# A change to a kernel

A Trainium2 kernel in raw Bass. Each change is traced through the code before it is run; then its result is given, and at the end why.

## The inputs

From the reference program:

~~~python
D_MODEL = 1024
BATCH = 1
SEQ = 128
DEPTH = 2
DEC_BATCH = 1
DEC_SEQ = 1024
PAST_LEN = 128
GRID_W = 64
N_MIXERS = 2
EXPAND = 2
D_INNER = EXPAND * D_MODEL
N_HEADS = 8
HEAD_DIM = D_INNER // (2 * N_HEADS)
V_DIM = 2 * HEAD_DIM
AXIS_DIM = HEAD_DIM // 2
ROPE_BASE = 10000.0
N_FOURIER_GROUPS = 8
FOURIER_GROUP_DIM = D_INNER // N_FOURIER_GROUPS
N_FOURIER_LAYERS = (DEPTH + 1) // 2
N_ATTN_LAYERS = DEPTH // 2
Q_BLOCK = 128
EPS = 1e-6
LAMBDA_STD = 0.1
kernel_name = 'hybrid_fnet_diffattn_dit_step'
_drawn_inputs = setup_inputs
def setup_inputs(seed: int = 0) -> dict:
    key = jax.random.key(seed)
    ks = jax.random.split(key, 19)
    nrm = jax.random.normal
    f32 = jnp.float32
    return {
        'x_prompt': nrm(ks[0], (BATCH, SEQ, D_MODEL), f32),
        'x_sample': nrm(ks[1], (DEC_BATCH, DEC_SEQ, D_MODEL), f32),
        'cache_k': nrm(ks[2], (DEC_BATCH, N_ATTN_LAYERS, PAST_LEN, N_HEADS, 2 * HEAD_DIM), f32),
        'cache_v': nrm(ks[3], (DEC_BATCH, N_ATTN_LAYERS, PAST_LEN, N_HEADS, V_DIM), f32),
        'c': nrm(ks[4], (DEC_BATCH, D_MODEL), f32),
        'c_ctx': nrm(ks[5], (D_MODEL,), f32),
        'norm_g': 1.0 + 0.01 * nrm(ks[6], (DEPTH, D_MODEL), f32),
        'w_ada': 0.5 * D_MODEL ** -0.5 * nrm(ks[7], (DEPTH, D_MODEL, 3 * D_MODEL), f32),
        'b_ada': 0.01 * nrm(ks[8], (DEPTH, 3 * D_MODEL), f32),
        'w_in_fourier': D_MODEL ** -0.5 * nrm(ks[9], (N_FOURIER_LAYERS, D_MODEL, 2 * D_INNER), f32),
        'w_out_fourier': D_INNER ** -0.5 * nrm(ks[10], (N_FOURIER_LAYERS, D_INNER, D_MODEL), f32),
        'w_in_attn': D_MODEL ** -0.5 * nrm(ks[11], (N_ATTN_LAYERS, D_MODEL, 4 * D_INNER), f32),
        'w_out_attn': D_INNER ** -0.5 * nrm(ks[12], (N_ATTN_LAYERS, D_INNER, D_MODEL), f32),
        'lam_q1': LAMBDA_STD * nrm(ks[13], (N_ATTN_LAYERS, HEAD_DIM), f32),
        'lam_k1': LAMBDA_STD * nrm(ks[14], (N_ATTN_LAYERS, HEAD_DIM), f32),
        'lam_q2': LAMBDA_STD * nrm(ks[15], (N_ATTN_LAYERS, HEAD_DIM), f32),
        'lam_k2': LAMBDA_STD * nrm(ks[16], (N_ATTN_LAYERS, HEAD_DIM), f32),
        'subln_g': 1.0 + 0.01 * nrm(ks[17], (N_ATTN_LAYERS, V_DIM), f32),
        'final_norm_g': 1.0 + 0.01 * nrm(ks[18], (D_MODEL,), f32),
    }
def setup_inputs(seed=0):
    import zlib
    import numpy as np
    out = dict(_drawn_inputs(seed))
    spreads = {}
    factors = {'cache_k': 7.531,
     'cache_v': 6.55,
     'norm_g': 5.907,
     'b_ada': 4.032,
     'lam_q1': 64.0,
     'lam_k1': 64.0,
     'lam_q2': 7.231,
     'lam_k2': 7.907,
     'subln_g': 63.831,
     'final_norm_g': 32.638}
    for name, (base, spread) in spreads.items():
        noise = np.random.default_rng([zlib.crc32(name.encode()), seed]).standard_normal(out[name].shape)
        drawn = base * np.exp(spread * noise) if base else spread * noise
        out[name] = __import__('jax').numpy.asarray(drawn.astype(out[name].dtype))
    for name, factor in factors.items():
        out[name] = (out[name] * factor).astype(out[name].dtype)
    return out
~~~

## The kernel

This version passes the check below. Parts that the changes do not touch are left out, as marked.

~~~python
import math
from contextlib import ExitStack
import numpy as np
import concourse.bass as bass
from concourse import mybir
F32 = mybir.dt.float32
F32R = mybir.dt.float32r
ALU = mybir.AluOpType
ACT = mybir.ActivationFunctionType
AX = mybir.AxisListType
P = 128
D = 1024
DT = D // P
NS = 1024
NP = 128
T = NS + NP
CH = 384
NCH = T // CH
TT = T // P
H = 8
E = 2048
ET = E // P
UC = 256
# ... lines 24 to 28 left out
SLOTS = 578
SPEC = 580
# ... lines 31 to 35 left out
BANK = 512
def split3(ap):
    return ap.rearrange("p (a b) -> p a b", a=NCH)
def passes(w_hi, w_lo, x_hi, x_lo):
    return ((w_hi, x_hi), (w_hi, x_lo), (w_lo, x_hi))
# ... lines 41 to 45 left out
        for semaphore in self.semaphores:
            nc.gpsimd.sem_clear(semaphore)
        for semaphore in self.cleared:
            nc.release_semaphore(semaphore)
        self.semaphores, self.cleared = [], self.semaphores
class InverseRms:
    def __init__(self, sh, sem, ps, name, first, stop, sum_bank, banks):
        self.sh, self.ps, self.first, self.stop, self.sum_bank, self.banks = sh, ps, first, stop, sum_bank, banks
# ... lines 54 to 62 left out
    def turns(self, pe):
        pe.wait_ge(self.inverted, 1)
        for t in range(self.first, self.stop):
            bank, at = self.banks[(t - self.first) // NCH], t % NCH
# ... lines 67 to 74 left out
        for k, bank in enumerate(self.banks):
# ... lines 76 to 81 left out
class HeadTiles:
    def __init__(self, nc, sh, q_d, k_d, past_k, v_d, past_v, g_d, y_d):
# ... lines 84 to 86 left out
        for s in range(2):
            for what, size, into in (("q", NS, self.q), ("k", KEYS, self.k)):
                pair = []
# ... lines 90 to 93 left out
        self.end = at
# ... lines 95 to 110 left out
class ProjectTiles:
# ... lines 112 to 123 left out
        self.w = [[tile(f"w{s}_{part}", [P, DT, UC], offset + 8192 * k) for k, part in enumerate(("hi", "lo"))]
                  for s, offset in enumerate((139264, 49152))]
# ... lines 126 to 138 left out
    def load_x(self, eng, x_src, c):
        tok = slice(c * CH, (c + 1) * CH)
        into = self.x_late[:, :, :] if c == NCH - 1 else self.x[:, :, tok]
# ... lines 142 to 179 left out
class FoldTiles:
# ... lines 181 to 185 left out
    def rows(self, k):
        d, odd = k % DT, k // DT
        return self.x[:, d, SLOTS * odd:SLOTS * (odd + 1)]
    def load_w(self, eng, w_u, j, q, d):
        eng.dma_start(self.w_raw[:, j % 3].rearrange("p a b -> p (a b)"), w_u[q, d]).then_inc(self.raw_in[j % 3], 16)
def modulated_gate(nc, sh, fold, x_in, cond, w_ada, b_ada, norm_g, lam_in, subln, final_g, ident, w_src, g_d, w_u):
    with ExitStack() as ctx:
        def at(name, shape, offset, dt=F32):
            return nc.alloc_sbuf_tensor_at(f"g_{name}", shape, dt, offset=sh.base + offset)
        def sem(name):
            return sh.own(nc.alloc_semaphore(f"g_{name}"))
        wada0 = at("wada0", [P, DT, 2 * D], 0)
        sq = at("sq", [P, 2, T], 65536)
        rows = at("rows", [2, 2 * D], 74752)
# ... lines 200 to 210 left out
        first = sh.ss[:, 0:2 * 514].rearrange("p (a b) -> p a b", b=514)
        rest = at("rest", [P, 2, SLOTS - 512], 149024)
        weighed = at("weighed", [P, 2, 2 * D], 189376)
        NQ = 2 * D // BANK
        ps = ctx.enter_context(nc.psum_tensor("g_ps", [P, 8, BANK], F32))
# ... lines 216 to 415 left out
        def _(dve):
# ... lines 417 to 487 left out
            def step(op):
# ... lines 489 to 492 left out
            def fold_tile(d):
# ... lines 494 to 497 left out
                for odd, (sign, other) in enumerate(signs):
                    one, late = first[:, odd, :], rest[:, odd, :]
# ... lines 500 to 508 left out
                for odd, (sign, other) in enumerate(signs):
                    two = fold.rows(DT * odd + d)
# ... lines 511 to 540 left out
def project(nc, sh, tiles, x_src, x_stored, rope, out, kept_d, past, ahead, heads):
# ... lines 542 to 560 left out
    with ExitStack() as ctx:
        def at(name, shape, offset, dt=F32):
            return nc.alloc_sbuf_tensor_at(f"p1_{name}", shape, dt, offset=sh.base + offset)
        def sem(name):
            return sh.own(nc.alloc_semaphore(f"p1_{name}"))
# ... lines 566 to 569 left out
        turned = at("turned", [P, 2, T], 67584)
# ... lines 571 to 591 left out
        ps = ctx.enter_context(nc.psum_tensor("p1_ps", [P, 8, BANK], F32))
# ... lines 593 to 602 left out
        inverse_rms = InverseRms(sh, sem, ps, "last", 2 * NCH, TT, 3, (7,))
        for semaphore in x_stored:
# ... lines 605 to 628 left out
            sem(f"own_{n}") for n in ("hi", "lo", "multiplied", "squared", "logged", "rooted", "factor", "scaled",
                                      "back", "gated"))
# ... lines 631 to 633 left out
        def near(n):
            return made_x[n % 2][:, 0, :]
        def far(n):
# ... lines 637 to 640 left out
        def _(sp):
# ... lines 642 to 647 left out
            def store_turned(n):
                name = "qk"[n // H]
                for b in range(2):
                    sp.wait_ge(cut_hi_done, 2 * n + b + 1)
                    for c in range(2):
                        rows = slice(64 * c, 64 * c + 64)
# ... lines 654 to 656 left out
                for b in range(2):
                    sp.wait_ge(cut_lo_done, 2 * n + b + 1)
                    for c in range(2):
                        rows = slice(64 * c, 64 * c + 64)
# ... lines 661 to 712 left out
            for j in range(H):
                p, i = j % 2, j // 2
                last = j >= H - 2
# ... lines 716 to 749 left out
        def _(pe):
# ... lines 751 to 833 left out
            def own_attention(n, at, drained_ahead):
                s = n % 2
                if at == 0:
# ... lines 837 to 839 left out
                    for half in range(2):
                        for j, (a, x) in enumerate(passes(*(part[:, s, half, :] for part in own_qk[0]),
                                                          *(part[:, s, half, :] for part in own_qk[1]))):
                            mm = pe.matmul(ps[:, SCORE, half * P:(half + 1) * P], a, x, start=(j == 0), stop=(j == 2),
                                           skip_group_check=True)
# ... lines 845 to 1014 left out
        def _(dve):
# ... lines 1016 to 1045 left out
            def sums(n):
# ... lines 1047 to 1052 left out
                dve.tensor_tensor(s_sum[:, 1], s_sum[:, 0], block_of(n, 0, 0), ALU.subtract).then_inc(s_summed, 1)
                dve.tensor_tensor(s_sum[:, 2], block_of(n, 0, 0), block_of(n, 1, 0), ALU.subtract).then_inc(s_summed, 1)
                dve.wait_ge(s_summed, 4 * (n - 1) + 2)
                dve.tensor_tensor(s_sum[:, 3], block_of(n, 0, 1), s_sum[:, 1], ALU.subtract).then_inc(s_summed, 1)
            def sums_lo(n, pair):
                dve.wait_ge(s_summed, 4 * n)
                dve.wait_ge(s_hi_done, s_ready(n, pair))
                both = slice(2 * pair, 2 * pair + 2)
                dve.tensor_tensor(s_lo[:, both], s_sum[:, both], s_hi[:, both].bitcast(F32), ALU.subtract).then_inc(s_lo_done, 1)
            def add(n, event, into, bank, to, ready):
                dve.wait_ge(proj_done, made(n, ready))
                dve.tensor_tensor(into, ps[:, bank, 0:CH], to, ALU.add).then_inc(combined, 1)
            def sine(n):
# ... lines 1066 to 1073 left out
                dve.scalar_tensor_tensor(turned[:, :, 0:NS], made_x[n % 2][:, :, 0:NS], SCALE if n < H else 1.0,
                                         cs[:, 1:2, 0:NS].to_broadcast([P, 2, NS]), ALU.mult, ALU.mult).then_inc(sined, 1)
            def cosine(n):
                dve.wait_ge(sined, n + 1)
                dve.scalar_tensor_tensor(made_x[n % 2][:], made_x[n % 2][:], SCALE if n < H else 1.0,
                                         cs[:, 0:1, :].to_broadcast([P, 2, T]), ALU.mult, ALU.mult).then_inc(cosined, 1)
            def rotate(n):
                dve.wait_ge(cosined, n + 1)
                for b in range(2):
                    x = made_x[n % 2][:, b, 0:NS]
                    dve.tensor_tensor(x, x, turned[:, 1 - b, 0:NS], ALU.add if b else ALU.subtract).then_inc(rotated, 1)
            def turned_lo(n, b):
                dve.wait_ge(rotated, 2 * n + 2)
                dve.wait_ge(cut_hi_done, 2 * n + b + 1)
                dve.tensor_tensor(cut_lo[:, b, :], made_x[n % 2][:, b, :], cut_hi[:, b, :].bitcast(F32),
                                  ALU.subtract).then_inc(cut_lo_done, 1)
            def scale(n):
                for b in range(2):
# ... lines 1092 to 1094 left out
                    dve.tensor_scalar(x, x, out["scale"][:, b:b + 1], None, ALU.mult).then_inc(scaled, 1)
            def past_split(c):
                dve.wait_ge(past_hi_done, c + 1)
                dve.tensor_tensor(past_lo[:, :], past_raw[:, :], past_hi[:, :].bitcast(F32), ALU.subtract).then_inc(past_lo_done, 1)
# ... lines 1099 to 1114 left out
            for n in range(1, UNITS):
# ... lines 1116 to 1119 left out
                add(n, "second", near(n)[:, chunk(1)], Z2, near(n)[:, chunk(0)], "sixth")
# ... lines 1121 to 1124 left out
                dve.wait_ge(combined, summed(n, "second"))
                add(n, "third", far(n)[:, chunk(0)], Z4, near(n)[:, chunk(1)], "seventh")
# ... lines 1127 to 1130 left out
                dve.tensor_tensor(far(n)[:, chunk(1)], far(n)[:, chunk(1)], far(n)[:, chunk(0)], ALU.add).then_inc(combined, 1)
# ... lines 1132 to 1134 left out
                add(n, "far_near", far(n)[:, chunk(0)], Z4, near(n)[:, chunk(1)], "far_near")
# ... lines 1136 to 1140 left out
                add(n, "near_far", near(n)[:, chunk(1)], Z3, near(n)[:, chunk(1)], "near_far")
# ... lines 1142 to 1147 left out
            for half in range(2):
                tiles.split_lo(dve, UNITS, 1, v_ready(0) - 1 + half, rows=slice(4 * half, 4 * half + 4))
            scale(UNITS - 1)
            def own_attention(n, at):
# ... lines 1152 to 1156 left out
                if at == 3:
# ... lines 1158 to 1160 left out
                    dve.tensor_scalar(own_ratio[:, :], own_lsum[:, 0:1], own_linv[:, 1:2], sh.neg_lam[:, 0:1],
                                      ALU.mult, ALU.mult).then_inc(own_weighed, 1)
                    dve.wait_ge(own_weighed, n + 1)
                    dve.scalar_tensor_tensor(own_e[:, 0, :], own_e[:, 1, :], own_ratio[:, 0:1], own_e[:, 0, :],
                                             ALU.mult, ALU.add).then_inc(own_combined, 1)
                if at == 5:
                    dve.wait_ge(own_hi, n + 1)
                    dve.tensor_tensor(own_at_lo[:, :], ps[:, TURN, 0:P], own_at_hi[:, :].bitcast(F32),
                                      ALU.subtract).then_inc(own_lo, 1)
                if at == 6:
                    dve.wait_ge(own_rooted, n + 1)
                    dve.tensor_tensor(own_ofac[:, :], own_orstd[:, :], own_linv[:, 0:1], ALU.mult).then_inc(own_factor, 1)
                if at == 8:
# ... lines 1174 to 1177 left out
                    dve.tensor_tensor(own_y[:, s], ps[:, SCORE, UC:2 * UC].rearrange("p (a b) -> p a b", a=2), own_g[:, s],
                                      ALU.mult).then_inc(own_gated, 1)
            for j in range(H):
                p = j % 2
                def next_lo():
                    n = UNITS + j + 1
                    dve.wait_ge(w_hi_done, v_ready(j + 1))
                    dve.tensor_tensor(tiles.w[1 - p][1][:].rearrange("p d c -> p (d c)"), tiles.w_raw[:, n % 2, :],
                                      tiles.w[1 - p][0][:].rearrange("p d c -> p (d c)").bitcast(F32), ALU.subtract).then_inc(w_lo_done, 1)
                for at, t in enumerate(ORDER):
# ... lines 1188 to 1190 left out
                    dve.tensor_tensor(v_lo[:, t, :], ps[:, 4 * p + at % 3, 0:UC], v_hi[:, t, :].bitcast(F32),
                                      ALU.subtract).then_inc(drained[p], 1)
                    own_attention(j, at)
def fourier_mix(nc, sh, fold, w_u, w_ny, g_d, y_d, dft_tok, dft_chan, ahead):
    with ExitStack() as ctx:
# ... lines 1196 to 1204 left out
        def sem(name):
            return sh.own(nc.alloc_semaphore(f"f_{name}"))
        TILE5 = 5
# ... lines 1208 to 1219 left out
        for q in range(2):
            for name, into in (("u_hi", u_hi), ("u_lo", u_lo)):
                tile, offset = own(f"{name}{q}", [P, 2, TILE5, QUAD], F32R)
                into.append(tile)
# ... lines 1224 to 1227 left out
        un_hi, _ = own("un_hi", [P, TILE5, P], F32R)
        un_lo, _ = own("un_lo", [P, TILE5, P], F32R)
        ny_rows, _ = own("ny_rows", [H, SLOTS])
# ... lines 1231 to 1239 left out
        chan_hi = aliased("chan_hi", [P, 4, P], F32R)
        chan_lo = aliased("chan_lo", [P, 4, P], F32R)
        late[0] = hp_at
        ab_hi = aliased("ab_hi", [P, 2, 2, SPEC], F32R)
        ab_lo = aliased("ab_lo", [P, 2, 2, SPEC], F32R)
        an_hi = aliased("an_hi", [P, SPEC], F32R)
        an_lo = aliased("an_lo", [P, SPEC], F32R)
        first_rows = aliased("first_rows", [1, 2 * BANK + 136])
        late[0] = sh.base + 30720
        y = aliased("y", [P, 2, 2, T])
        g = aliased("g", [P, 3, 2, T])
        ps = ctx.enter_context(nc.psum_tensor("f_ps", [P, 8, BANK], F32))
# ... lines 1252 to 1255 left out
        gate_step = sem("gate_step")
# ... lines 1257 to 1267 left out
        ny_copied = sem("ny_copied")
        ny_turned = sem("ny_turned")
        const_hi = sem("const_hi")
        const_lo = sem("const_lo")
        tok_done = sem("tok_done")
        spec_hi = sem("spec_hi")
# ... lines 1274 to 1281 stand in the diff
        sh.heads_stored = [(semaphore, 16 * H // 2) for semaphore in y_out]
        for semaphore in fold.stored:
            sh.own(semaphore)
        BLOCKS = [(0, 0), (0, 1), (1, 1), (1, 0)]
        CHUNKS = len(BLOCKS) * DT
        BANKS = len(BLOCKS) * TILE5
        NY = BANKS % 8
        NY_HALVES = (slice(0, 288), slice(288, SLOTS))
        def token_tile(t):
            return slice(t * P, min((t + 1) * P, SLOTS))
        def rows(t):
            return P if t < 4 else REST
# ... lines 1294 to 1296 left out
        for name, width in (("e0", EVEN), ("e1", EVEN), ("e4", 324), ("e2", 256), ("e3", 256),
                            ("o0", EVEN), ("o1", EVEN), ("o4", 66), ("o2", 256), ("o3", 256)):
            cols[name] = slice(start, start + width)
            start += width
        block = ctx.enter_context(nc.Block())
        def wait_chunk(eng, j):
            b, d = j // DT, j % DT
            if d == DT - 1:
                eng.wait_ge(bank_done, TILE5 * (b + 1))
# ... lines 1306 to 1309 left out
        first_piece = {}
        count = 0
        for n in UNITS:
            first_piece[n] = count
            count += 2 if n == H else 4
        def pieces(n):
# ... lines 1316 to 1321 stand in the diff
        def _(sp):
            def load_w(j):
                q = BLOCKS[j // DT][0]
                sp.wait_ge(w_summed, j - 2)
                fold.load_w(sp, w_u, j, q, j % DT)
            sp.dma_start(ny_raw[:, :], w_ny).then_inc(ny_in, 16)
            for j in range(3, CHUNKS):
                load_w(j)
                if j == 3 * DT + 2:
                    sp.wait_ge(bank_done, TILE5 * 3)
                    sp.dma_start(tok_raw[:, :], dft_tok).then_inc(tok_in, 16)
                    sp.dma_start(chan_raw[:, :], dft_chan).then_inc(chan_in, 16)
            def load_row(n):
                s = n % 2
                for tile, row in ((ab_hi, an_hi), (ab_lo, an_lo)):
# ... lines 1337 to 1342 left out
            sp.wait_ge(spec_lo, first_piece[H] + 2)
# ... lines 1344 to 1346 left out
            for n in range(H):
                s = n % 2
                if n + 2 < H:
                    sp.wait_ge(chan_done, n + 1)
                    load_row(n + 2)
# ... lines 1352 to 1358 stand in the diff
        @block.tensor
        def _(pe):
            for j in range(CHUNKS):
                b, d = j // DT, j % DT
                q, odd = BLOCKS[b]
# ... lines 1364 to 1367 left out
                for t in range(TILE5):
                    bank = TILE5 * b + t
                    if d == 0 and bank >= 8:
                        pe.wait_ge(bank_lo, bank - 8 + 1)
                    for p, (a, x) in enumerate(passes(h_hi[:, d, token_tile(t)], h_lo[:, d, token_tile(t)],
                                                      w_hi[:, j % 3, :], w_lo[:, j % 3, :])):
                        mm = pe.matmul(ps[0:rows(t), bank % 8, :], a, x, start=(d == 0 and p == 0),
# ... lines 1375 to 1381 left out
            for d in range(DT):
                for p, (a, x) in enumerate(passes(ny_hi[:, d, :], ny_lo[:, d, :], hp_hi[:, d, :], hp_lo[:, d, :])):
                    for half, part in enumerate(NY_HALVES):
                        mm = pe.matmul(ps[0:H, NY + half, 0:part.stop - part.start], a, x[:, part], start=(d == 0 and p == 0),
                                       stop=(d == DT - 1 and p == 2))
            mm.then_inc(ny_done, 1)
            pe.wait_ge(const_lo, 2)
            pe.wait_ge(bank_lo, BANKS)
# ... lines 1390 to 1403 stand in the diff
                        t = int(name[1])
                        if n == H:
                            hi, lo = (x[0:rows(t), t, :] for x in (un_hi, un_lo))
                        else:
                            hi, lo = (x[q][0:rows(t), what == "B", t, at_col:at_col + P] for x in (u_hi, u_lo))
# ... lines 1409 to 1415 stand in the diff
                s = n % 2
                pe.wait_ge(spec_lo, first_piece[n] + 4)
# ... lines 1418 to 1443 stand in the diff
            pe.wait_ge(bank_lo, BANKS + 1)
            tokens(H)
            tokens(1)
            for n in range(H):
                spectra(n)
# ... lines 1449 to 1451 left out
        def _(pool):
            pool.memset(un_hi[:].bitcast(F32), 0.0).then_inc(zeroed, 1)
            pool.memset(un_lo[:].bitcast(F32), 0.0).then_inc(zeroed, 1)
            def gate_rows(n):
                s = n % 2
# ... lines 1457 to 1473 stand in the diff
            def weights_hi(j):
                act.wait_ge(w_summed, j + 1)
                if j >= 3:
                    wait_chunk(act, j - 3)
                act.copy(w_hi[:, j % 3, :], w_sum[:, j % 2, :]).then_inc(w_hi_done, 1)
            def rows_hi(k):
                h_hi = (hp_hi, hm_hi)[k // DT]
                act.copy(h_hi[:, k % DT, :], fold.rows(k)).then_inc(fold_hi, 1)
            def drain(bank):
                b, t = bank // TILE5, bank % TILE5
                q, odd = BLOCKS[b]
                act.wait_ge(bank_done, bank + 1)
                act.copy(u_hi[q][0:rows(t), odd, t, :], ps[0:rows(t), bank % 8, :]).then_inc(bank_hi, 1)
# ... lines 1487 to 1491 left out
            act.copy(ny_hi[:].rearrange("p d g -> p (d g)"), ny_raw[:, :]).then_inc(ny_split, 1)
            for d in range(DT):
                rows_hi(DT + d)
                weights_hi(DT + d + 1)
                if d == 0:
                    for semaphore in fold.stored:
                        act.wait_ge(semaphore, 16 * H)
                    for t in range(TILE5):
                        drain(t)
            for j in range(2 * DT, CHUNKS):
                if j + 1 < CHUNKS:
                    weights_hi(j + 1)
                if j % DT == 0:
                    for t in range(TILE5):
                        drain(TILE5 * (j // DT - 1) + t)
            act.wait_ge(tok_in, 16)
            act.copy(tok_hi[:, :], tok_raw[:, :]).then_inc(const_hi, 1)
            act.wait_ge(chan_in, 16)
            act.copy(chan_hi[:].rearrange("p a b -> p (a b)"), chan_raw[:, :]).then_inc(const_hi, 1)
            for t in range(TILE5):
                drain(TILE5 * 3 + t)
            act.wait_ge(ny_done, 1)
            for half, part in enumerate(NY_HALVES):
                act.copy(ny_rows[:, part], ps[0:H, NY + half, 0:part.stop - part.start]).then_inc(ny_copied, 1)
# ... lines 1516 to 1522 stand in the diff
                what, part = pieces(n)[k]
                piece = first_piece[n] + k
                act.wait_ge(tok_done, piece + 1)
                span, wide = spectrum_at(part), width(what, part)
                if n == H:
                    into, held = an_hi[0:H, span], H
# ... lines 1529 to 1535 stand in the diff
                if n == 0:
# ... lines 1537 to 1555 stand in the diff
                dve.wait_ge(raw_in[j % 3], 16 * (j // 3) + 16)
                if j >= 2:
                    dve.wait_ge(w_lo_done, j - 1)
                odd = BLOCKS[j // DT][1]
                dve.tensor_tensor(w_sum[:, j % 2, :], w_raw[:, j % 3, 0, :], w_raw[:, j % 3, 1, :],
                                  ALU.subtract if odd else ALU.add).then_inc(w_summed, 1)
            def weights_lo(j):
                dve.wait_ge(w_hi_done, j + 1)
                dve.tensor_tensor(w_lo[:, j % 3, :], w_sum[:, j % 2, :], w_hi[:, j % 3, :].bitcast(F32),
                                  ALU.subtract).then_inc(w_lo_done, 1)
            def rows_lo(k):
                h_hi, h_lo = ((hp_hi, hp_lo), (hm_hi, hm_lo))[k // DT]
                dve.wait_ge(fold_hi, k + 1)
                dve.tensor_tensor(h_lo[:, k % DT, :], fold.rows(k), h_hi[:, k % DT, :].bitcast(F32),
                                  ALU.subtract).then_inc(fold_lo, 1)
            def drain(bank):
                b, t = bank // TILE5, bank % TILE5
                q, odd = BLOCKS[b]
                dve.wait_ge(bank_hi, bank + 1)
                dve.tensor_tensor(u_lo[q][0:rows(t), odd, t, :], ps[0:rows(t), bank % 8, :],
                                  u_hi[q][0:rows(t), odd, t, :].bitcast(F32), ALU.subtract).then_inc(bank_lo, 1)
# ... lines 1577 to 1582 left out
            dve.tensor_tensor(ny_lo[:].rearrange("p d g -> p (d g)"), ny_raw[:, :],
                              ny_hi[:].rearrange("p d g -> p (d g)").bitcast(F32), ALU.subtract).then_inc(ny_split, 1)
            for d in range(DT):
# ... lines 1586 to 1588 left out
                if d == 0:
                    for t in range(TILE5):
                        drain(t)
            for j in range(2 * DT, CHUNKS):
# ... lines 1593 to 1595 left out
                if j % DT == 0:
                    for t in range(TILE5):
                        drain(TILE5 * (j // DT - 1) + t)
            dve.wait_ge(const_hi, 1)
            dve.tensor_tensor(tok_lo[:, :], tok_raw[:, :], tok_hi[:, :].bitcast(F32), ALU.subtract).then_inc(const_lo, 1)
            dve.wait_ge(const_hi, 2)
            dve.tensor_tensor(chan_lo[:].rearrange("p a b -> p (a b)"), chan_raw[:, :],
                              chan_hi[:].rearrange("p a b -> p (a b)").bitcast(F32), ALU.subtract).then_inc(const_lo, 1)
            for t in range(TILE5):
# ... lines 1605 to 1611 stand in the diff
            def spectrum_lo(n, k):
                what, part = pieces(n)[k]
                piece = first_piece[n] + k
                dve.wait_ge(spec_hi, piece + 1)
                span, wide = spectrum_at(part), width(what, part)
                if n == H:
                    into, hi, held = an_lo[0:H, span], an_hi[0:H, span], H
# ... lines 1619 to 1656 stand in the diff
                if n == 0:
# ... lines 1658 to 1663 stand in the diff
            return nc.alloc_sbuf_tensor_at(f"o{layer}_{name}", shape, dt, offset=sh.base + offset)
        def sem(name):
            return sh.own(nc.alloc_semaphore(f"o{layer}_{name}"))
        LAST = NCH - 1
        w_at, y_at = ((49152, 0), (0, 131072))[layer]
        w = at("w", [P, DT, 2, ET, P], w_at, F32R)
# ... lines 1670 to 1673 left out
        ps = ctx.enter_context(nc.psum_tensor(f"o{layer}_ps", [P, 8, BANK], F32))
        for semaphore, count in stored:
# ... lines 1676 to 1690 left out
        if y_out is not None:
            last_rms = InverseRms(sh, sem, ps, "last", 2 * NCH, TT, 0, (1,))
# ... lines 1693 to 1700 left out
        place = {step: k for k, step in enumerate(order)}
        def chunk(c):
            return slice(c * CH, (c + 1) * CH)
# ... lines 1704 to 1766 left out
        def _(pe):
            def products(d, e):
                for j, (a, m) in enumerate(passes(w[:, d, 0, e, :], w[:, d, 1, e, :], y_hi[:, e, :], y_lo[:, e, :])):
# ... lines 1770 to 1809 left out
        def _(act):
            def w_hi(e):
                act.wait_ge(w_in[e % 2], 16 * (e // 2 + 1))
                act.copy(w[:, :, 0, e, :], w_raw[:, e % 2, :].rearrange("p (d c) -> p d c", c=P)).then_inc(w_hi_done, 1)
            def y_hi_half(c, e):
# ... lines 1815 to 1818 left out
                act.copy(y_hi[:, e, :], y_raw[:, k % NR, :]).then_inc(y_hi_done, 1)
# ... lines 1820 to 1860 left out
        def _(dve):
            def w_lo(e):
                dve.wait_ge(w_hi_done, e + 1)
                dve.tensor_tensor(w[:, :, 1, e, :], w_raw[:, e % 2, :].rearrange("p (d c) -> p d c", c=P),
                                  w[:, :, 0, e, :].bitcast(F32), ALU.subtract).then_inc(w_lo_done, 1)
            def y_lo_half(c, e):
                k = place[c, e]
                dve.wait_ge(y_hi_done, k + 1)
                dve.tensor_tensor(y_lo[:, e, :], y_raw[:, k % NR, :], y_hi[:, e, :].bitcast(F32), ALU.subtract).then_inc(y_lo_done, 1)
            def evict(c, d):
# ... lines 1871 to 1873 left out
                for m, tok in enumerate((slice(0, min(CH, cut)), slice(min(CH, cut), CH))):
                    if tok.stop > tok.start:
                        op = dve.scalar_tensor_tensor(x[d][:, tok], ps[:, d, tok], sh.mod[:, layer, 2 * DT + d, m:m + 1], x[d][:, tok],
                                                      ALU.mult, ALU.add)
# ... lines 1878 to 1885 left out
            def normalise(tile, d, factor):
                dve.scalar_tensor_tensor(tile, tile, sh.final_g[:, d:d + 1], factor, ALU.mult, ALU.mult).then_inc(normed, 1)
# ... lines 1888 to 1920 left out
            def mix(block):
                near, far = [block(k, 0) for k in range(2)], [block(k, 1) for k in range(2)]
# ... lines 1923 to 1959 left out
def attention(nc, sh, keys_in, g_d, y_d, ahead):
    with ExitStack() as ctx:
        def sb(name, shape, dt=F32):
            return ctx.enter_context(nc.sbuf_tensor(f"a_{name}", shape, dt))
        def sem(name):
            return sh.own(nc.alloc_semaphore(f"a_{name}"))
# ... lines 1966 to 1970 left out
        on = at("on", [P, 2, UC], 153600)
# ... lines 1972 to 1976 left out
        ps = ctx.enter_context(nc.psum_tensor("a_ps", [P, 8, BANK], F32))
# ... lines 1978 to 1982 left out
        for semaphore, count in sh.values_stored:
# ... lines 1984 to 1990 left out
        turned = sem("turned")
# ... lines 1992 to 2000 left out
        gated = sem("gated")
# ... lines 2002 to 2004 left out
        def rotations(eng, rotate):
            for pair in range(H // 2):
                last = pair == H // 2 - 1
                for m in range(0 if pair == 0 else 2, STEPS + 2):
                    rotate(pair, m, last)
        def step(i, m, last):
# ... lines 2011 to 2169 left out
        def _(dve):
            def rotate(pair, m_, last):
# ... lines 2172 to 2177 left out
                def low_half(at_step, n):
# ... lines 2179 to 2183 left out
                    into = at_lo[:, tiles[0]:tiles[-1] + 1, :].rearrange("p a b -> p (a b)")
                    hi = at_hi[:, tiles[0]:tiles[-1] + 1, :].rearrange("p a b -> p (a b)").bitcast(F32)
# ... lines 2186 to 2257 left out
        sh = Shared()
        sh.semaphores, sh.cleared = [], []
        def sb(name, shape):
            return ctx.enter_context(nc.sbuf_tensor(name, shape, F32))
        sh.ones = sb("ones", [P, P])
        sh.cond = sb("cond_silu", [P, DT, 2])
        sh.bias = sb("ada_bias", [P, 2, 3 * DT, 2])
        sh.norm_g = sb("norm_g_cols", [P, 2, DT, 2])
        sh.ident = sb("ident", [P, P])
        sh.rms = sb("rms", [P, TT])
        sh.eps = sb("eps", [P, 1])
        sh.mod = sb("mod", [P, 2, 3 * DT, 2])
        sh.ss = sb("ss", [P, T])
        sh.neg_lam = sb("neg_lam", [P, 1])
        sh.subln = sb("subln_col", [P, 2])
        sh.final_g = sb("final_g_col", [P, DT])
        sh.base = (nc.sbuf_base + 31) // 32 * 32
# ... lines 2275 to 2308 left out
    half = np.arange(NS // 4)
# ... lines 2310 to 2319 left out
def tables():
# ... lines 2321 to 2350 left out
    near = np.concatenate([np.cos(angles(c, j, UC)), np.ones((1, P))])
    far = np.concatenate([np.cos(angles(c, mirrored, UC)), np.ones((1, P))])
# ... lines 2353 to 2357 left out
def pair_order():
    half, axis, f = np.meshgrid(np.arange(2), np.arange(2), np.arange(32), indexing="ij")
    first = (half * P + axis * 64 + f).reshape(-1)
    return np.concatenate([first, first + 32])
def rows_of_half():
    second, axis, f = np.meshgrid(np.arange(2), np.arange(2), np.arange(32), indexing="ij")
# ... lines 2364 to 2366 left out
def layout(i):
# ... lines 2368 to 2372 left out
    def columns(v):
        v = v.reshape(*v.shape[:-1], -1, P)
        return np.moveaxis(v, -1, 0)
# ... lines 2376 to 2380 left out
    near, far = channel_pairs()
    wu = np.stack([wu[..., near], wu[..., far]], axis=2)
    mirror, rows = mirror_order(), rows_of_half()
# ... lines 2384 to 2411 left out
    for kind, shapes in (("ExternalInput", INPUTS), ("ExternalOutput", OUTPUTS), ("Internal", SCRATCH)):
# ... lines 2413 to 2425 left out
~~~

## The check

Each version is built for the chip and then run in the instruction-level simulator with its race detector on. The run must end, and the outputs must be finite and agree with the reference within bounds. A version can fail by a data race, a semaphore race, a deadlock, NaN or inf, wrong values, a read of memory that it has not written, or a refusal by the build. The simulator fills memory that was never written with NaN and refuses most reads of bytes that still belong to an earlier tile.

## Change 1, to the kernel above

~~~diff
--- before.py
+++ after.py
@@ -1274,8 +1274,8 @@
         spec_lo = sem("spec_lo")
         row_in = [sem(f"row_in{s}") for s in range(2)]
         chan_done = sem("chan_done")
-        ctx_gated = sem("ctx_gated")
         rows_out = sem("rows_out")
+        last_gated = sem("last_gated")
         gated = sem("gated")
         g_in = [sem(f"g_in{s}") for s in range(3)]
         y_out = [nc.alloc_semaphore(f"f_y_out{s}") for s in range(2)]
@@ -1316,6 +1316,14 @@
             return PIECES[:2] if n == H else PIECES
         def spectrum_at(part):
             return (slice(0, 324), slice(324, SPEC))[part]
+        flat = ps[:, :, :].rearrange("p a b -> p (a b)")
+        def two(first, second, wide, rows=slice(0, P)):
+            begin, step = min(first, second), abs(second - first)
+            x = flat[rows, begin:begin + 2 * step].rearrange("p (a b) -> p a b", b=step)
+            return (x if second > first else x[:, ::-1, :])[:, :, 0:wide]
+        def homes(n):
+            rest = 3 * (n % 2) * BANK
+            return rest + BANK, rest + 2 * BANK, rest
         def width(what, part):
             return 324 if part == 0 else 256
         @block.sync
@@ -1352,7 +1360,10 @@
                 if n == H - 2:
                     sp.wait_ge(tok_done, first_piece[H - 1] + 4)
                     ahead(sp)
-                sp.wait_ge(gated, n + 1)
+                if n < H - 1:
+                    sp.wait_ge(gated, n + 1)
+                else:
+                    sp.wait_ge(last_gated, 1)
                 sp.dma_start(y_d[n], y[:, s]).then_inc(y_out[s], 16)
                 if n + 3 < H:
                     sp.dma_start(g[:, n % 3], g_d[n + 3]).then_inc(g_in[n % 3], 16)
@@ -1390,14 +1401,14 @@
             def turn_ny():
                 pe.wait_ge(ny_copied, 2)
                 for t in range(TILE5):
-                    mm = pe.transpose(ps[0:rows(t), NY + 2, H * t:H * t + H], ny_rows[:, token_tile(t)], sh.ident[0:H, 0:H])
+                    mm = pe.transpose(ps[0:rows(t), NY, H * t:H * t + H], ny_rows[:, token_tile(t)], sh.ident[0:H, 0:H])
                 mm.then_inc(ny_turned, 1)
             def tokens(n):
                 q, at_col = n // 4, (n % 4) * P
                 for k, (what, part) in enumerate(pieces(n)):
                     piece = first_piece[n] + k
-                    if piece >= 3:
-                        pe.wait_ge(spec_lo, piece - 2)
+                    if piece >= 2:
+                        pe.wait_ge(spec_lo, piece - 1)
                     kind = "eo"[what == "B"]
                     order = [f"{kind}0", f"{kind}1", f"{kind}4"] if part == 0 else [f"{kind}2", f"{kind}3"]
                     for m, name in enumerate(order):
@@ -1409,7 +1420,7 @@
                         wide = cols[name].stop - cols[name].start
                         into = slice(REST_AT, REST_AT + wide) if name == "o4" else slice(0, wide)
                         for p, (a, x) in enumerate(passes(hi, lo, tok_hi[0:rows(t), cols[name]], tok_lo[0:rows(t), cols[name]])):
-                            mm = pe.matmul(ps[:, piece % 3, into], a, x, start=(m == 0 and p == 0),
+                            mm = pe.matmul(ps[:, 6 + piece % 2, into], a, x, start=(m == 0 and p == 0),
                                            stop=(m == len(order) - 1 and p == 2), skip_group_check=True)
                     mm.then_inc(tok_done, 1)
             def spectra(n):
@@ -1418,26 +1429,14 @@
                 pe.wait_ge(row_in[s], 32 * (n // 2) + 32)
                 if n >= 2:
                     pe.wait_ge(gated, n - 1)
-                def moving(tile, m, kind):
-                    x = tile[:, s, m, :]
-                    if kind == 0:
-                        return x[:, 0:256], x[:, 324:580]
-                    return x[:, 1:257], x[:, 324:580]
-                for near in range(2):
-                    bank = 3 + 2 * s + near
-                    for m in range(2):
-                        for p, (a, tile) in enumerate(passes(chan_hi[:, near + 2 * m, :], chan_lo[:, near + 2 * m, :], ab_hi, ab_lo)):
-                            for half, x in enumerate(moving(tile, m, near)):
-                                pe.matmul(ps[:, bank, 256 * half:256 * half + 256], a, x,
-                                          start=(m == 0 and p == 0 and half == 0), stop=(m == 1 and p == 2),
-                                          skip_group_check=True)
-                if n >= 1:
-                    pe.wait_ge(ctx_gated, n)
                 for near in range(2):
                     for m in range(2):
                         for p, (a, tile) in enumerate(passes(chan_hi[:, near + 2 * m, :], chan_lo[:, near + 2 * m, :], ab_hi, ab_lo)):
-                            mm = pe.matmul(ps[:, 7, 68 * near:68 * near + 68], a, tile[:, s, m, 256:324],
-                                           start=(m == 0 and p == 0), stop=(m == 1 and p == 2), skip_group_check=True)
+                            first, last = m == 0 and p == 0, m == 1 and p == 2
+                            pe.matmul(ps[:, 3 * s + 1 + near, 0:324], a, tile[:, s, m, near:near + 324], start=first, stop=last,
+                                      skip_group_check=True)
+                            mm = pe.matmul(ps[:, 3 * s, 256 * near:256 * near + 256], a, tile[:, s, m, 324:580],
+                                           start=first and near == 0, stop=last, skip_group_check=True)
                 mm.then_inc(chan_done, 1)
             tokens(0)
             turn_ny()
@@ -1457,17 +1456,16 @@
                 f, fc = first_rows[:, 0:2 * BANK], first_rows[:, 2 * BANK:2 * BANK + 136]
                 ya, yb, ga, gb = y[0:1, s, 0, :], y[0:1, s, 1, :], g[0:1, n % 3, 0, :], g[0:1, n % 3, 1, :]
                 pool.wait_ge(g_in[n % 3], 16 * (n // 3) + 16)
-                pool.wait_ge(rows_out, 3 * n + 3)
+                pool.wait_ge(rows_out, n + 1)
                 pool.tensor_tensor(ya[:, NS + 64:T], fc[:, 3:67], ga[:, NS + 64:T], ALU.mult)
                 pool.tensor_tensor(yb[:, NS + 64:T], fc[:, 71:135], gb[:, NS + 64:T], ALU.mult)
                 pool.tensor_tensor(yb[:, NS:NS + 1], fc[:, 70:71], gb[:, NS:NS + 1], ALU.mult)
                 pool.tensor_tensor(ya[:, 767:768], fc[:, 0:1], ga[:, 767:768], ALU.mult)
-                pool.tensor_tensor(yb[:, 0:1], fc[:, 69:70], gb[:, 0:1], ALU.mult).then_inc(ctx_gated, 1)
-                pool.wait_ge(gate_step, 7 * n + 7)
+                pool.tensor_tensor(yb[:, 0:1], fc[:, 69:70], gb[:, 0:1], ALU.mult)
                 pool.tensor_tensor(ya[:, 512:767], f[:, 1:256], ga[:, 512:767], ALU.mult)
                 pool.tensor_tensor(ya[:, 768:NS], f[:, 256:512], ga[:, 768:NS], ALU.mult)
                 pool.tensor_tensor(yb[:, 512:NS], f[:, 512:NS], gb[:, 512:NS], ALU.mult).then_inc(gated, 1)
-            for n in range(H):
+            for n in range(H - 1):
                 gate_rows(n)
         @block.scalar
         def _(act):
@@ -1516,7 +1514,7 @@
             def ny_hi_half():
                 act.wait_ge(ny_turned, 1)
                 act.wait_ge(zeroed, 2)
-                ny_bank = ps[:, NY + 2, 0:TILE5 * H].rearrange("p (t g) -> p t g", g=H)
+                ny_bank = ps[:, NY, 0:TILE5 * H].rearrange("p (t g) -> p t g", g=H)
                 act.copy(un_hi[:, 0:4, 0:H], ny_bank[:, 0:4, :])
                 act.copy(un_hi[0:REST, 4, 0:H], ny_bank[0:REST, 4, :]).then_inc(bank_hi, 1)
             def spectrum_hi(n, k):
@@ -1529,7 +1527,7 @@
                 else:
                     held = P - (what == "B")
                     into = ab_hi[0:held, n % 2, int(what == "B"), span]
-                act.copy(into, ps[0:held, piece % 3, 0:wide]).then_inc(spec_hi, 1)
+                act.copy(into, ps[0:held, 6 + piece % 2, 0:wide]).then_inc(spec_hi, 1)
             for n in UNITS[:3]:
                 for k in range(len(pieces(n))):
                     spectrum_hi(n, k)
@@ -1537,19 +1535,18 @@
                     ny_hi_half()
             for n in range(H):
                 if n + 2 < H:
-                    spectrum_hi(n + 2, 0)
-                act.wait_ge(gate_step, 7 * n + 2)
-                if n >= 1:
-                    act.wait_ge(gated, n)
-                for near in range(2):
-                    act.copy(first_rows[:, near * BANK:(near + 1) * BANK], ps[0:1, 3 + 2 * (n % 2) + near, :]).then_inc(rows_out, 1)
-                if n + 2 < H:
-                    spectrum_hi(n + 2, 1)
-                act.wait_ge(gate_step, 7 * n + 5)
-                act.copy(first_rows[:, 2 * BANK:2 * BANK + 136], ps[0:1, 7, 0:136]).then_inc(rows_out, 1)
-                for k in range(2, 4):
-                    if n + 2 < H:
+                    for k in range(4):
                         spectrum_hi(n + 2, k)
+                if n < H - 1:
+                    act.wait_ge(gate_step, 7 * n + 7)
+                    if n >= 1:
+                        act.wait_ge(gated, n)
+                    near, far, rest = homes(n)
+                    for k, home in enumerate((near, far)):
+                        act.copy(first_rows[:, k * BANK:(k + 1) * BANK].rearrange("p (a b) -> p a b", b=256),
+                                 two(home, rest + 256 * k, 256, slice(0, 1)))
+                    act.copy(first_rows[:, 2 * BANK:2 * BANK + 136].rearrange("p (a b) -> p a b", b=68),
+                             two(near + 256, far + 255, 68, slice(0, 1))).then_inc(rows_out, 1)
         @block.vector
         def _(dve):
             def weights_sum(j):
@@ -1605,7 +1602,7 @@
                 drain(TILE5 * 3 + t)
             def ny_lo_half():
                 dve.wait_ge(bank_hi, BANKS + 1)
-                ny_bank = ps[:, NY + 2, 0:TILE5 * H].rearrange("p (t g) -> p t g", g=H)
+                ny_bank = ps[:, NY, 0:TILE5 * H].rearrange("p (t g) -> p t g", g=H)
                 dve.tensor_tensor(un_lo[:, 0:4, 0:H], ny_bank[:, 0:4, :], un_hi[:, 0:4, 0:H].bitcast(F32), ALU.subtract)
                 dve.tensor_tensor(un_lo[0:REST, 4, 0:H], ny_bank[0:REST, 4, :], un_hi[0:REST, 4, 0:H].bitcast(F32),
                                   ALU.subtract).then_inc(bank_lo, 1)
@@ -1619,38 +1616,52 @@
                 else:
                     held = P - (what == "B")
                     into, hi = (x[0:held, n % 2, int(what == "B"), span] for x in (ab_lo, ab_hi))
-                dve.tensor_tensor(into, ps[0:held, piece % 3, 0:wide], hi.bitcast(F32), ALU.subtract).then_inc(spec_lo, 1)
+                dve.tensor_tensor(into, ps[0:held, 6 + piece % 2, 0:wide], hi.bitcast(F32), ALU.subtract).then_inc(spec_lo, 1)
             def gate(n):
                 s = n % 2
-                f, fc = ps[:, 3 + 2 * s:5 + 2 * s, :].rearrange("p a b -> p (a b)"), ps[:, 7, :]
+                near, far, rest = homes(n)
                 ya, yb, ga, gb = y[:, s, 0, :], y[:, s, 1, :], g[:, n % 3, 0, :], g[:, n % 3, 1, :]
                 def pair(x, begin, step, take):
                     return x[:, begin:begin + 2 * step].rearrange("p (a b) -> p a b", b=step)[:, :, take]
-                def turned(x, begin, step, take):
-                    return x[:, begin:begin + 2 * step].rearrange("p (a b) -> p a b", b=step)[:, ::-1, take]
+                def columns(x, step):
+                    return x[:, 0:step + 1:step].rearrange("p (a b) -> p a b", b=1)
                 dve.wait_ge(chan_done, n + 1)
                 dve.wait_ge(g_in[n % 3], 16 * (n // 3) + 16)
                 if n >= 2:
                     dve.wait_ge(y_out[s], 16 * (n // 2))
-                dve.tensor_tensor(ya[:, 0:NS], f, ga[:, 0:NS], ALU.mult).then_inc(gate_step, 1)
-                dve.tensor_tensor(yb[:, 0:768:767], f[:, 0:768:767], gb[:, 0:768:767], ALU.mult).then_inc(gate_step, 1)
+                dve.tensor_tensor(pair(ya, 0, 256, slice(0, 256)), two(near, rest, 256), pair(ga, 0, 256, slice(0, 256)), ALU.mult)
+                dve.tensor_tensor(pair(ya, 512, 256, slice(0, 256)), two(far, rest + 256, 256), pair(ga, 512, 256, slice(0, 256)),
+                                  ALU.mult).then_inc(gate_step, 1)
+                dve.tensor_tensor(columns(yb, 767), two(near, far + 255, 1), columns(gb, 767), ALU.mult).then_inc(gate_step, 1)
                 if n + 2 < H:
                     spectrum_lo(n + 2, 0)
-                dve.tensor_tensor(pair(ya, NS, 64, slice(0, 64)), pair(fc, 2, 69, slice(0, 64)), pair(ga, NS, 64, slice(0, 64)), ALU.mult).then_inc(gate_step, 1)
-                dve.tensor_tensor(pair(yb, NS + 1, 63, slice(0, 63)), turned(fc, 3, 68, slice(0, 63)),
+                dve.tensor_tensor(pair(ya, NS, 64, slice(0, 64)), two(near + 258, far + 258, 64), pair(ga, NS, 64, slice(0, 64)), ALU.mult).then_inc(gate_step, 1)
+                dve.tensor_tensor(pair(yb, NS + 1, 63, slice(0, 63)), two(far + 258, near + 259, 63),
                                   pair(gb, NS + 1, 63, slice(0, 63)), ALU.mult).then_inc(gate_step, 1)
-                dve.tensor_tensor(yb[:, NS:T:127], fc[:, 2:135:132], gb[:, NS:T:127], ALU.mult).then_inc(gate_step, 1)
+                dve.tensor_tensor(columns(yb[:, NS:T], 127), two(near + 258, far + 321, 1), columns(gb[:, NS:T], 127),
+                                  ALU.mult).then_inc(gate_step, 1)
                 if n + 2 < H:
                     spectrum_lo(n + 2, 1)
-                dve.wait_ge(rows_out, 3 * n + 2)
-                dve.tensor_tensor(pair(yb, 1, 511, slice(0, 255)), turned(f, 1, 511, slice(0, 255)),
+                dve.tensor_tensor(pair(yb, 1, 511, slice(0, 255)), two(far, near + 1, 255),
                                   pair(gb, 1, 511, slice(0, 255)), ALU.mult).then_inc(gate_step, 1)
-                dve.tensor_tensor(pair(yb, 0, 512, slice(256, 512)), turned(f, 0, 512, slice(256, 512)),
+                dve.tensor_tensor(pair(yb, 0, 512, slice(256, 512)), two(rest + 256, rest, 256),
                                   pair(gb, 0, 512, slice(256, 512)), ALU.mult).then_inc(gate_step, 1)
                 if n + 2 < H:
                     spectrum_lo(n + 2, 2)
                 if n + 2 < H:
                     spectrum_lo(n + 2, 3)
+            def gate_rows(n):
+                s = n % 2
+                near, far, rest = homes(n)
+                ya, yb, ga, gb = y[0:1, s, 0, :], y[0:1, s, 1, :], g[0:1, n % 3, 0, :], g[0:1, n % 3, 1, :]
+                one = flat[0:1, :]
+                dve.wait_ge(gate_step, 7 * n + 7)
+                for into, gain, begin, end, home in ((ya, ga, NS + 64, T, near + 259), (yb, gb, NS + 64, T, far + 258),
+                                                     (yb, gb, NS, NS + 1, far + 257), (ya, ga, 767, 768, near + 256),
+                                                     (yb, gb, 0, 1, far + 256), (ya, ga, 512, 767, near + 1),
+                                                     (ya, ga, 768, NS, rest), (yb, gb, 512, 768, far)):
+                    dve.tensor_tensor(into[:, begin:end], one[:, home:home + end - begin], gain[:, begin:end], ALU.mult)
+                dve.tensor_tensor(yb[:, 768:NS], one[:, rest + 256:rest + 512], gb[:, 768:NS], ALU.mult).then_inc(last_gated, 1)
             for n in UNITS[:3]:
                 for k in range(len(pieces(n))):
                     spectrum_lo(n, k)
@@ -1658,6 +1669,7 @@
                     ny_lo_half()
             for n in range(H):
                 gate(n)
+            gate_rows(H - 1)
 def out_project(nc, sh, layer, y_src, w_src, x_src, x_dst, tiles, stored, y_out=None, following=None):
     with ExitStack() as ctx:
         def at(name, shape, offset, dt=F32):
~~~

### Trace

**Step 1. The hunks.**
- Semaphores: `ctx_gated` leaves, `last_gated` enters.
- Helpers `flat`, `two`, `homes`: flat PSUM columns, set n%2 owning banks 3s (rest), 3s+1 (near), 3s+2 (far).
- SP: the store of n=7 waits on `last_gated`.
- PE: `turn_ny` goes to bank NY; `tokens` uses banks 6 and 7; `spectra` is regrouped.
- Pool: one `rows_out` per unit, no `gate_step` wait, units 0 to 6.
- ACT: four `spectrum_hi` first, then three row copies.
- DVE: `ny_bank`, `spectrum_lo` bank, `gate` sources, new `gate_rows` for n=7.

**Step 2. Bank NY.** BANKS = 4·5 = 20, so NY = 4, and the `ny_rows` products sit in banks 4 and 5. Does the transpose overwrite bank 4 before it is copied out? `pe.wait_ge(ny_copied, 2)` waits for both copies. ACT reads after `ny_turned`, DVE after `bank_hi` 21, and PE's `pe.wait_ge(bank_lo, BANKS + 1)` precedes spectra(1), which next writes bank 4. Shapes agree with `rows(t)`.

**Step 3. Token banks 6 and 7.** Their last drained indices are 14 and 15; `pe.wait_ge(bank_lo, BANKS)` stands before the tokens. Piece 2 writes bank 6 and waits for `spec_lo` 1, so piece 0 was read by both engines. Piece 3 waits for 2; piece 4 for 3; general piece k for k−1. Two banks, distance two: correct. ACT comes before DVE on a piece through `spec_hi`, so the two never meet in one bank. Bank 14 filled only 66 rows, but index 6 (t=1) had filled all 128 earlier, so any gap column holds finite written data, and banks 0 to 2 earlier held the same kind of leftovers.

**Step 4. Accumulation in `spectra`.** Near and far banks each see one start, at m=0, p=0, over columns 0:324. In bank 3s, `start=first and near == 0` clears the bits once. Does the near=1 group accumulate on stale data? The Trainium skill's PSUM page says `first_mm` clears the whole 2 KiB bank's bits and that a matmul without it overwrites where the bit is clear. Columns 256:512 are untouched since that clear, so the first near=1 matmul overwrites. No second start falls in that bank. The far operand `near:near + 324` is tile columns 1:325; column 324 belongs to part 1, already waited for through `spec_lo` at `first_piece[n] + 4`. Its result, far+323, is never read.

**Step 5. Column map.** Old f was near tile 0:256, rest, far tile 1:257, rest. New: f[i]=near+i; f[256+i]=rest+i; f[512+i]=far+i; f[768+i]=rest+256+i. Old fc[i] is near+256+i, and fc[68+i] is tile 256+i, which is far+255+i.

**Step 6. Sources in `gate`.**
- `two(near, rest, 256)`: begin rest, step 512, reversed: near then rest. This is ya 0:512.
- `two(far, rest+256, 256)`: step 768, reversed; its slice ends at rest+1792, at most 3328 of 4096.
- `two(near, far+255, 1)`: f[0] and f[767], step 767; `columns` takes 0 and 767. Both are [P,2,1].
- Context: fc[2]=near+258, fc[71]=far+258; reversed pair far+258 and near+259=fc[3]; last pair fc[2] and fc[134]=far+321. All agree.
- `two(far, near + 1, 255)` gives f[512] then f[1]; `two(rest + 256, rest, 256)` gives f[768] then f[256]. Agree.
Each instruction has one PSUM input, with partitions in dim 0. The removed lines already used a reversed middle dim with DVE; ACT's reversed read has the same three-dimensional form.

**Step 7. Row copies.** For k=0 ACT writes near, rest; for k=1 far, rest+256; then `two(near + 256, far + 255, 68)`, step 511, yields fc. The layout Pool reads is unchanged.

**Step 8. Does ACT collide with DVE in the set's banks?** The removed `rows_out` wait in `gate` used to separate them. Now ACT waits `gate_step` 7n+7. Counting increments in `gate`: ya second half 1, columns 2, context 3, 4, 5, then 6 and 7. Seven, with the first ya operation ahead in VectorE's FIFO. After step 7 DVE touches banks 6, 7 and then the other set. gate(n+2) waits `chan_done`, and spectra(n+2) waits `gated` n+1, which follows `rows_out` n+1. Both engines' uses of the set are therefore over before PE rewrites it.

**Step 9. Pool without `gate_step`.** Pool's row-0 writes follow DVE's through ACT: gate_step 7n+7, copies, `rows_out` n+1. `first_rows` is rewritten only after `act.wait_ge(gated, n)`; at n=1 that is gate_rows(0). The unincremented Pool operations precede the incrementing one on different destination columns, and all lie on partition 0, hence one core.

**Step 10. Cycle test.** n=0: ACT's spectrum_hi(2,2) needs token piece 2 of unit 2, which needs `spec_lo` of its piece 0. DVE issues that after two gate increments, waiting on `chan_done` 1, inputs and ACT's `spec_hi` of that piece. Piece 3 needs piece 1's `spec_lo`, issued after increment 5. Neither depends on ACT's row copies, and steps 6 and 7 no longer wait on them. Then ACT gets 7, Pool gates 0, SP stores. n=3: gate waits y_out[1] at 16, store 1, gated 2; earlier iterations supply it. n=5 is the last with tokens. n=6: ACT waits gate_step 49 and gated 6. spectra(7) waits gated 6, gate_rows(5). The PE lines placing tokens(n+2) are left out; their place after spectra(n) is implied by the ab slot reuse, which this diff does not alter.

**Step 11. The last unit.** `gate_rows(7)` waits 56. Its homes: near+259=fc[3], far+258=fc[71], far+257=fc[70], near+256=fc[0], far+256=fc[69], near+1, rest, far, rest+256: the same values Pool used. No other engine reads the set then. g is held since gate(7). All nine writes precede `last_gated` on VectorE's FIFO, and SP waits for that before storing y[:, 1]. `gated` ends at 7; the printed waits ask for at most 7. `ctx_gated` has no remaining printed wait.

**Step 12. Weighing.** No fault was found. The riskiest new access is ACT's row-0 read of a whole PSUM set beside DVE and PE; `act.wait_ge(gate_step, 7 * n + 7)` and PE's `gated` wait close it. Residual doubt lies in how the builder takes chained slices of reversed and size-1 dims. The forecast is a pass.

Verdict before the run: it passes the check (chance of passing: 87 in 100).

### Result

The version passed the check. It also gave the right result on a Trainium2 chip.

## Why change 1 passed

A near version failed with a semaphore race:

~~~text
SemaphoreRace: DVE (I-4223) increments semaphore 204:f_gated from 7 to 8 and is not ordered after SP (I-2372)'s wait for it >= 7, which can be met by Pool (I-3550) (incremented it to 7) and also by this update: on hardware the wait may pass after either.
~~~

From that version to this one:

~~~diff
--- before.py
+++ after.py
@@ -1276,4 +1276,5 @@
         chan_done = sem("chan_done")
         rows_out = sem("rows_out")
+        last_gated = sem("last_gated")
         gated = sem("gated")
         g_in = [sem(f"g_in{s}") for s in range(3)]
@@ -1360,5 +1361,8 @@
                     sp.wait_ge(tok_done, first_piece[H - 1] + 4)
                     ahead(sp)
-                sp.wait_ge(gated, n + 1)
+                if n < H - 1:
+                    sp.wait_ge(gated, n + 1)
+                else:
+                    sp.wait_ge(last_gated, 1)
                 sp.dma_start(y_d[n], y[:, s]).then_inc(y_out[s], 16)
                 if n + 3 < H:
@@ -1658,5 +1662,5 @@
                                                      (ya, ga, 768, NS, rest), (yb, gb, 512, 768, far)):
                     dve.tensor_tensor(into[:, begin:end], one[:, home:home + end - begin], gain[:, begin:end], ALU.mult)
-                dve.tensor_tensor(yb[:, 768:NS], one[:, rest + 256:rest + 512], gb[:, 768:NS], ALU.mult).then_inc(gated, 1)
+                dve.tensor_tensor(yb[:, 768:NS], one[:, rest + 256:rest + 512], gb[:, 768:NS], ALU.mult).then_inc(last_gated, 1)
             for n in UNITS[:3]:
                 for k in range(len(pieces(n))):
~~~

It could most easily have broken where unit 7's row gate moves from Pool to DVE. `gate_rows(H - 1)` on DVE waits only for DVE's own `gate_step`, 7·7 + 7 = 56. PE's `pe.wait_ge(gated, n - 1)` before `spectra(7)` asks for 6, which is Pool's unit 5. Nothing printed orders Pool's unit 6 before DVE's rows for unit 7.

The near version let both raise `gated`. Its message says DVE (I-4223) takes `f_gated` from 7 to 8 unordered after SP (I-2372)'s wait for 7, which Pool (I-3550) or DVE could meet. In the code that is SP's wait before storing `y_d[6]`: DVE's increment could stand in for Pool's, and the store could read `y[:, 0]` before Pool has gated its first row. That outcome on a chip was not run.

The passing version raises `last_gated` from DVE, and SP waits `sp.wait_ge(last_gated, 1)` at n = 7. Only Pool now raises `gated`, seven times, so each value from 1 to 7 names one unit. The rule, that a wait must not be satisfiable by a different, unordered increment, comes from the message.

The spectra sets' banks hold too: `act.wait_ge(gate_step, 7 * n + 7)` and PE's `gated` wait keep the engines apart there.

The trace in hindsight. The forecast was right. Step 11 came nearest to the deciding point: DVE raises `last_gated`, SP waits on it, and `gated` ends at 7. It counts the values but never asks whether DVE's unit 7 is ordered after Pool's unit 6, the missing order that the separate semaphore makes harmless here. Step 10 holds the missing fact, "spectra(7) waits gated 6, gate_rows(5)", without drawing that conclusion. Step 12 ranked the shared PSUM set as riskiest instead. Step 10 inferred the place of `tokens(n+2)` from left-out lines. The pass settles, for the build and simulator, the doubt over reversed and size-1 slices; the chip run gave the right result as well.

To carry over. When the last unit's work moves to another engine, check whether its increment on the shared semaphore is ordered after the old engine's previous one or after the wait for it; if neither, one increment can satisfy the other's wait, and a separate semaphore removes the ambiguity.
